# A change to a kernel

A Trainium2 kernel in raw Bass. Each change is traced through the code before it is run; then its result is given, and at the end why.

## The inputs

From the reference program:

~~~python
D_MODEL = 1024
BATCH = 1
SEQ = 256
DEPTH = 2
GRID_W = 64
CTX_LEN = 256
HEAD_DIM = 64
A_HEADS = 8
A_KV_HEADS = 2
B_HEADS = 8
NB_KH_MAX = 8
NB_KW = 16
C_HEADS = 16
C_KV_HEADS = 2
C_WINDOW = 128
Q_BLOCK = 128
D_FF = 2816
CONV_W = 3
ROPE_THETA = 10000.0
LN_EPS = 1e-5
RMS_EPS = 1e-6
NEG = -1e30
DN_ALPHA = (2 * DEPTH) ** 0.25
DN_BETA = (8 * DEPTH) ** -0.25
N_EVEN = (DEPTH + 1) // 2
N_ODD = DEPTH // 2
A_Q = A_HEADS * HEAD_DIM
A_KV = A_KV_HEADS * HEAD_DIM
B_W = B_HEADS * HEAD_DIM
EVEN_IN = A_Q + 2 * A_KV + 3 * B_W
EVEN_MIX = A_Q + B_W
C_Q = C_HEADS * HEAD_DIM
C_KV = C_KV_HEADS * HEAD_DIM
ODD_IN = C_Q + 2 * C_KV
ODD_MIX = C_Q
EPS = 1e-6
CONV_CH = 512
CONV_WIDTH = 31
N_HEADS = 8
V_DIM = 2 * HEAD_DIM
QK_W = N_HEADS * 2 * HEAD_DIM
ATTN_W = N_HEADS * V_DIM
ROPE_BASE = 10000.0
POOL_CH = 512
POOL_WINDOWS = (2, 4, 8, 16)
POOL_GROUP = POOL_CH // len(POOL_WINDOWS)
N_BRANCH = 3
D_FF_2 = -(-(8 * D_MODEL) // (3 * 256)) * 256
N_MOD = 6
COL_A = 0
def setup_inputs(seed=0):
    out = dict(first_inputs(seed))
    for name, value in second_inputs(seed + 1).items():
        if name != "x":
            out[name + "_2"] = value
    return out
def setup_inputs(seed=0):
    import zlib
    import numpy as np
    out = dict(_drawn_inputs(seed))
    spreads = {}
    factors = {'ctx': 4.601,
     'ada_b': 5.574,
     'ev_q_gain': 8.0,
     'ev_k_gain': 8.0,
     'ev_rpb': 8.0,
     'od_sink': 8.0,
     'ffn_conv_b': 8.0,
     'g_pre_mix_2': 6.291,
     'g_post_mix_2': 6.661,
     'b_gate_2': 8.0,
     'conv_b_2': 8.0,
     'conv_ln_g_2': 8.0,
     'conv_ln_b_2': 8.0,
     'lam_q1_2': 8.0,
     'lam_k1_2': 8.0,
     'lam_q2_2': 3.695,
     'lam_k2_2': 4.314,
     'subln_g_2': 8.0,
     'g_pre_ffn_2': 5.025,
     'g_post_ffn_2': 7.005}
    for name, (base, spread) in spreads.items():
        noise = np.random.default_rng([zlib.crc32(name.encode()), seed]).standard_normal(out[name].shape)
        drawn = base * np.exp(spread * noise) if base else spread * noise
        out[name] = __import__('jax').numpy.asarray(drawn.astype(out[name].dtype))
    for name, factor in factors.items():
        out[name] = (out[name] * factor).astype(out[name].dtype)
    return out
~~~

## The kernel

This version passes the check below. Parts that the changes do not touch are left out, as marked.

~~~python
from contextlib import ExitStack
import math
import numpy as np
import concourse.bass as bass
from concourse import mybir
F32 = mybir.dt.float32
F32R = mybir.dt.float32r
ALU = mybir.AluOpType
ACT = mybir.ActivationFunctionType
AX_X = mybir.AxisListType.X
P = 128
D = 1024
KC = D // P
S = 256
TOK = 2 * S
TT = TOK // P
HD = 64
FF = 2816
FC = FF // P
# ... lines 20 to 38 left out
    at, out = 0, {}
# ... lines 40 to 49 left out
C_COS, C_SIN, C_ONE, C_ID, C_ROT, C_HEAD, C_EDGE = 0, S, 2 * S, 2 * S + P, 2 * S + 2 * P, 2 * S + 3 * P, 2 * S + 4 * P
# ... lines 51 to 54 left out
ROOTS, NORMS, X_READS = 5, 4 * KC, 4 * KC
class Linear:
    def __init__(self, name, groups, tiles, n, emptied, kind="features", halved=True, source=None, first=0, skip=0):
        self.name, self.groups, self.tiles, self.n, self.kind, self.halved = name, groups, tiles, n, kind, halved
        self.emptied = emptied if isinstance(emptied, tuple) else (emptied, emptied)
        self.per = len(tiles)
        self.source, self.first, self.skip = source or name, first, skip
        self.step = 8 if name.startswith("branch") else RING if self.per == 1 else 2
    def tiles_of(self, g, j):
        return self.tiles[j]
    def halved_at(self, g):
        return self.halved
def plan_linears():
# ... lines 68 to 71 left out
    for l in range(2):
# ... lines 73 to 82 left out
        plan.append(Linear(f"mix1_{l}", 8, [8], n, "scalar"))
        plan += [Linear(f"up1_{l}", 2 * FC, [8], n, "vector"), Linear(f"down1_{l}", 8, DOWN, n, "scalar")]
    plan += [Linear(f"{k}_0_ctx", 8, [8], S, "scalar", source=f"{k}_0", first=S) for k in ("k", "v")]
    for l in range(2):
        n = TOK if l == 0 else S
        if l == 1:
            plan += [Linear(f"{k}_1_ctx", 8, [8], S, "scalar", source=f"{k}_1", first=S) for k in ("k", "v")]
        plan += [Linear(f"glu_{l}", 8, [8], n, ("scalar", "vector")), Linear(f"p_{l}", 4, [8], n, "scalar"),
                 Linear(f"q_{l}", 8, [8], n, "scalar")]
        plan += [Linear(f"{k}_{l}", 8, [8], S, "scalar") for k in ("k", "v")]
        plan += [Linear(f"gate_{l}_{i}", 8, [8], n, "scalar") for i in range(3)]
        plan += [
# ... lines 95 to 101 stand in the diff
        if l == 0:
            modulation(2, 1, 0)
        plan += [Linear(f"up2_{l}", 2 * FC, [8], n, ("scalar", "vector"))]
        if l == 0:
            plan += [Linear("down2_0", 4, DOWN, n, "scalar")]
            plan += [Linear(f"down2_0_{k}", 4, DOWN, S, "scalar", source="down2_0", first=first, skip=4)
                     for k, first in (("ctx", S), ("lat", 0))]
        else:
            plan += [Linear("down2_1", 8, DOWN, n, "scalar")]
    slab, emptied, last, half = 0, {"scalar": 0, "vector": 0}, {0: None, 1: None}, 0
# ... lines 112 to 114 left out
        L.empty0 = dict(emptied)
        L.before = dict(last)
# ... lines 117 to 124 left out
def build(nc, T):
    LIN, ORDER = plan_linears()
    ctx = ExitStack()
    with ctx:
        def sem(name):
            return ctx.enter_context(nc.semaphore(name))
        bank = [ctx.enter_context(nc.psum_tensor(f"bank{i}", [P, 512], F32)) for i in range(8)]
# ... lines 132 to 136 left out
        def view(name, at, words, dt=F32):
            return nc.alloc_sbuf_tensor_at(name, [P, words], dt, offset=at)
        def sb(name, words):
            return view(name, region(words), words)
        R_H, R_L = region(KC * TOK), region(KC * TOK)
        R_1, R_2, R_C = region(24 * TOK), region(24 * TOK), region(8 * TOK)
# ... lines 143 to 147 left out
        HF = view("h_space", R_H, KC * TOK)
        LF = view("l_space", R_L, KC * TOK)
        SC_ = view("conv_space", R_C, 8 * TOK)
        TMP_ = sb("tmp", 2 * TOK)
        RS_ = sb("rstd", TOK)
# ... lines 153 to 160 left out
        small = sb("small", 16)
        nsink = sb("minus_sink", 16)
        NS = 32
        smax = sb("smax", NS)
        ssum = sb("ssum", NS)
        srec = sb("srec", NS)
        ssink = sb("ssink", NS)
        assert where[0] <= nc.sbuf_usable_end
# ... lines 169 to 180 stand in the diff
        ROOT = [RS_[:, :], TMP_[:, 0:TOK]]
        VT = VT_[:, :].rearrange("p (t d) -> p t d", t=TT)
        MOD = mod[:, :].rearrange("p (k j s) -> p k j s", k=4, s=2)
        MDS = mods[:, :].rearrange("p (l k c s) -> p l k c s", l=2, k=4, s=2)
        UW = S + 2 * CONV_PAD
        U_ = BIG[:, 16 * TOK:16 * TOK + 4 * 2 * UW]
        U = U_.rearrange("p (c s n) -> p c s n", c=4, s=2)
        PW = S + 2 * POOL_PAD
        PADS = BIG[:, 0:12 * PW]
        PP = PADS[:, 0:8 * PW].rearrange("p (c s n) -> p c s n", c=4, s=2)
# ... lines 191 to 197 left out
        ONES, IDENT = con[:, C_ONE:C_ONE + P], con[:, C_ID:C_ID + P]
        ROT, HEADS = con[:, C_ROT:C_ROT + P], con[:, C_HEAD:C_HEAD + P]
        PROB = [HS[:, i, :] for i in range(6)]
        PROBT = [HS[:, 6 + i, :] for i in range(2)]
        PAIR_PROBT = PROBT + [SC[:, 2 + i, :] for i in range(2)]
        PAIR_SCORES = [bank[i] for i in (2, 3, 4, 1)]
        DIFF_SCORES = [bank[i] for i in (2, 3, 4, 0)]
        OUTB = bank[7]
        def vcol(layer, at, n=1):
# ... lines 207 to 209 left out
        emptied = {"scalar": sem("banks_emptied_by_scalar"), "vector": sem("banks_emptied_by_vector")}
# ... lines 211 to 213 left out
        silu_c, padded_clear, rows_clear, pick_ready = sem("silu_c_ready"), sem("padded_clear"), sem("mod_rows_clear"), sem("pick_ready")
        high_ready, low_ready = sem("weights_high_ready"), sem("weights_low_ready")
        t_ready, hh_ready = sem("values_to_halve"), sem("high_half_ready")
        half_ready = sem("scalar_streams_ready")
        h_ready = sem("both_halves_ready")
# ... lines 219 to 223 left out
        stat_done = sem("stat_done")
        root_ready = sem("root_ready")
        norm_ready = sem("normed_chunk_ready")
# ... lines 227 to 230 left out
        hsq_ready, hsum_done, hroot_ready, hnorm_done = sem("head_square"), sem("head_sum"), sem("head_root"), sem("head_norm")
        sc_done, nm_ready, ex_ready, pr_ready = sem("scores_done"), sem("max_ready"), sem("exp_ready"), sem("probs_ready")
        tr_done, pt_ready, pv_done, o_ready = sem("probs_turned"), sem("turned_copied"), sem("pv_done"), sem("o_ready")
        sig_ready, tap_ready = sem("sigmoid_ready"), sem("conv_centre_ready")
        hid_ready = sem("hidden_ready")
        conv_ready = sem("conv_ready")
# ... lines 237 to 243 stand in the diff
        tap_done = sem("filter_tap_done")
        value_turned, value_copied = sem("values_turned"), sem("values_copied")
        merge_step = sem("merge_sum_done")
        small_ready = sem("small_ready")
        class Own:
            def __init__(self, eng, s):
# ... lines 250 to 261 left out
        class At:
# ... lines 263 to 283 left out
            def halved(self, j):
# ... lines 285 to 300 left out
        def turns(eng, L, body, ahead=None, between=None):
            def group(at):
                if ahead is not None:
                    for j in range(L.per):
                        ahead(at.later(j + AHEAD_SLABS))
                        if between is not None:
                            between(at.g * L.per + j)
                if body is not None:
                    body(at)
            whole = L.groups // L.step
            whole = whole if whole > 3 else 0
            for g in range(L.step if whole else L.groups):
                group(At(L, g, g % L.step, None))
            if whole:
                with eng.Fori(1, whole - 1) as turn:
                    for u in range(L.step):
                        group(At(L, turn * L.step + u, u, turn))
                for g in range((whole - 1) * L.step, L.groups):
                    group(At(L, g, g % L.step, None))
        def begin(L, ahead):
            for k in range(AHEAD_SLABS):
                ahead((At(L, k // L.per, k // L.per, None), k % L.per))
        def streams(ap, ns):
            return ap.rearrange("p (s n) -> p s n", s=ns)
        def units_pair(qchunk, kchunk, chunk0, vcols, tiles, mask, sink, shared):
            out = []
            for c in range(8 if sink else 4):
                for qt in tiles:
# ... lines 329 to 331 left out
                    halves = [slice(HD * i, HD * i + HD) for i in range(2)]
                    out.append(dict(
# ... lines 334 to 339 left out
                        rows=halves, out=O[:, chunk0 + c, qt * P:(qt + 1) * P]))
            return out
        def units_diff(tiles):
            out = []
            for h in range(8):
                for qt in tiles:
# ... lines 346 to 349 left out
                    out.append(dict(subs=subs, T=keys.stop - keys.start, masks=None, diff=True, sink=None,
                                    v=[[VT[:, k0 + t, h * P:(h + 1) * P] for t in range((keys.stop - keys.start) // P)]],
                                    rows=[slice(0, P)], out=O[:, h, qt * P:(qt + 1) * P]))
# ... lines 353 to 379 left out
        for share, last in zip(TAP_SHARE, CONV_DONE):
# ... lines 381 to 383 left out
        def _(sp):
# ... lines 385 to 407 left out
        def _(pe):
            n = Tally()
            def linear(name, rhs, waits=(), extra=None, arriving=None, between=None):
# ... lines 411 to 425 left out
                def tile(at, j, i, kc):
# ... lines 427 to 429 left out
                    first, last = kc == 0, j == L.per - 1 and i == tiles - 1
                    if L.halved_at(at.u):
                        high, low = rhs(kc, at)
# ... lines 433 to 439 left out
                def arrived(kc):
                    pe.wait_ge(arriving[0], arriving[1] + kc + 1)
                def group(at):
# ... lines 443 to 458 left out
                    kc = 0
# ... lines 460 to 485 left out
            def mod_turn(name):
                space = MODS[name][1]
                n["rows"] += 1
                pe.wait_ge(rows_copied, n["rows"])
# ... lines 490 to 493 left out
            def stat(src, chunks, width, ready, b):
# ... lines 495 to 498 left out
                ins.then_inc(stat_done, 1)
            def rope(chunk, after):
# ... lines 501 to 504 left out
                pe.matmul(bank[2 + n["rope"] % 2][:, 0:S], ROT, chunk, start=True, stop=True).then_inc(rope_mm, 1)
            def value_turn(src, last, tiles):
                n["value"] += 1
                j = n["value"]
                pe.wait_ge(emptied["scalar"], last)
# ... lines 510 to 514 left out
            def values_by_token(name, spaces, beside=None):
                L = LIN[name]
                at, tiles = L.empty0["scalar"], L.n // P
                def extra(g):
# ... lines 519 to 524 left out
            def attend(name):
                units, beside = ATT[name], BESIDE[name]
                diff = units[0]["diff"]
                sets = 1 if diff else 2
                banks, probt = (DIFF_SCORES, PROBT) if diff else (PAIR_SCORES, PAIR_PROBT)
# ... lines 530 to 536 left out
                def turn(u):
                    for i in range(sets):
                        k = sets * u + i
# ... lines 540 to 542 left out
                        src = PROB[(2 * u + 2 - sets + i) % 6]
                        for t in range(units[u]["T"] // P):
                            ins = pe.transpose(bank[5 + k % 2][:, t * P:(t + 1) * P], src[:, t * P:(t + 1) * P], IDENT)
                        ins.then_inc(tr_done, 1)
                def values(u):
                    pe.wait_ge(pt_ready, t0 + sets * (u + 1))
                    if u0 + u:
                        pe.wait_ge(o_ready, u0 + u)
                    unit = units[u]
# ... lines 552 to 560 stand in the diff
                for u in range(len(units)):
                    if u + AHEAD < len(units):
                        scores(u + AHEAD)
                    for k in range(u * slabs // len(units), (u + 1) * slabs // len(units)):
                        if k == 16:
                            pe.wait_ge(rows_copied, n["rows"] + 1)
                        mod_slab(beside[k // 16], k % 16)
# ... lines 568 to 571 left out
                if not diff:
                    pe.wait_ge(rows_copied, n["rows"] + 2)
# ... lines 574 to 579 left out
            def chunk_ready(count=KC):
                n["h"] += count
                return [(h_ready, n["h"])]
# ... lines 583 to 601 left out
            pe.wait_ge(silu_c, 1)
# ... lines 603 to 607 left out
            for l in range(2):
                w = TOK if l == 0 else S
                if l == 0:
                    linear("ev_qk", of_h(TOK), arriving=coming())
                    def head_norm(g):
# ... lines 613 to 615 left out
                        pe.matmul(bank[6 + g % 2][:, :], HEADS, QK[:, 8 + g, :], start=True, stop=True).then_inc(hsum_done, 1)
# ... lines 617 to 626 left out
                else:
# ... lines 628 to 634 left out
                    pe.wait_ge(emptied["scalar"], LIN["od_q"].empty0["scalar"] + 8)
# ... lines 636 to 667 left out
            for l in range(2):
                w = TOK if l == 0 else S
                linear(f"glu_{l}", of_h(w), arriving=coming())
                linear(f"p_{l}", of_h(w))
                linear(f"q_{l}", of_h(w))
                eq, ek = (LIN[f"{k}_{l}"].empty0["scalar"] for k in ("q", "k"))
                linear(f"k_{l}", of_h(LIN[f"k_{l}"].n), extra=lambda g: rope(QK[:, g, 0:S], (emptied["scalar"], eq + g + 1)))
                values_by_token(f"v_{l}", VALUES2,
                                lambda g: rope(QK[:, 8 + g, 0:S], (emptied["scalar"], ek + g + 1)))
                for i in range(3):
                    linear(f"gate_{l}_{i}", of_h(w), extra=lambda g: conv_norm(8 * i + g, l, w))
# ... lines 679 to 699 stand in the diff
                for part in beside:
                    stored()
                linear(f"out_{l}", of_h(w), arriving=coming())
                if l == 0:
                    mod_rows("2_1_0", range(3))
                else:
                    mod_rows("2_1_2", range(3))
                stat(lambda c: QK[:, 8, 0:w], 1, w, presum, 3)
# ... lines 708 to 711 left out
                stat(lambda c: QK[:, 8 + c, 0:w], KC, w, sq_ready, 3)
# ... lines 713 to 732 left out
        def _(act):
            n = Tally()
            def ahead(what):
# ... lines 736 to 740 left out
                nc.scalar.copy(wh[:, cols], raw[:, cols]).then_inc(high_ready, 1)
            def products(name, body, between=None):
                turns(act, LIN[name], body, ahead, between)
# ... lines 744 to 758 left out
            def values_by_token(name, spaces, beside=None, between=None):
                L = LIN[name]
                tiles, first = L.n // P, L.first // P
                def turned(c):
# ... lines 763 to 765 left out
                    nc.scalar.copy(VT[:, first:first + tiles, c * P:(c + 1) * P], src).then_inc(value_copied, 1)
                def one(at):
                    act.wait_ge(slab_done, at.full())
                    nc.scalar.copy(spaces[at.g % 2][:, 0:L.n], bank[at.u % 2][:, 0:L.n]).then_inc(emptied["scalar"], 1)
# ... lines 770 to 775 left out
            def mod_copy(name):
                L, (b, space, _) = LIN["mod" + name], MODS[name]
                act.wait_ge(slab_done, At(L, 3, 1, None).full())
                nc.scalar.copy(space[:, 0:256], bank[b][:, 0:256]).then_inc(rows_copied, 1)
            def gated(name, k, gate, ns, beside=None):
                def one(at):
# ... lines 782 to 784 left out
                    for s in range(ns):
                        cols = slice(s * S, s * S + S)
                        ins = nc.scalar.activation(TMP[:, at.u % 2, cols], bank[at.u % 2][:, cols], ACT.Copy,
                                                   scale=MOD[:, k, bass.ds(at.g + gate, 1), s])
# ... lines 789 to 793 left out
            def squares(src, dst, count, ready, done=sq_ready):
                for c in range(count):
                    n[ready] += 1
                    act.wait_ge(ready, n[ready])
                    nc.scalar.activation(dst(c), src(c), ACT.Square).then_inc(done, 1)
            def root(b, w, scale, eps, first=0):
                n["stat"] += 1
                act.wait_ge(stat_done, n["stat"])
                nc.scalar.activation(RS_[:, first:first + w], bank[b][:, 0:w], ACT.Sqrt, scale=scale,
                                     bias=small[:, eps:eps + 1]).then_inc(root_ready, 1)
            def high(dst, src, count, w, ready=None):
                for c in range(count):
# ... lines 806 to 808 left out
                    nc.scalar.copy(dst(c)[:, 0:w], src(c)[:, 0:w]).then_inc(hh_ready, 1)
# ... lines 810 to 812 left out
            def modulate(l, k, kind, shift, ns, rooted, L=None, before=None):
                mine = range(ns) if rooted else range(ns - 1)
                for step in range(KC + 2):
# ... lines 816 to 818 left out
                    if 0 <= c < KC and len(mine):
# ... lines 820 to 826 left out
                        for s in mine:
                            cols = slice(s * S, s * S + S)
                            src = O[:, c, cols] if rooted else X[:, c, cols]
                            ins = nc.scalar.activation(O[:, c, cols], src, ACT.Identity, scale=MDS[:, l, kind, c, s:s + 1],
                                                       bias=MOD[:, k, shift + c, s:s + 1])
# ... lines 832 to 843 left out
            def gain(ln, vl, c, w):
                n["norm"] += 1
                act.wait_ge(norm_ready, n["norm"])
                nc.scalar.activation(X[:, c, 0:w], X[:, c, 0:w], ACT.Identity, scale=vcol(vl, V1["ln_g"] + 8 * ln + c),
                                     bias=vcol(vl, V1["ln_b"] + 8 * ln + c)).then_inc(x_ready, 1)
# ... lines 849 to 857 left out
            def modulated(l, k, c, s):
# ... lines 859 to 861 left out
                nc.scalar.activation(O[:, c, cols], O[:, c, cols], ACT.Identity, scale=MDS[:, l, 0, c, s:s + 1],
                                     bias=MOD[:, k, c, s:s + 1]).then_inc(half_ready, 1)
# ... lines 864 to 874 left out
            def attend(name, finish, vl=0):
                units, beside = ATT[name], BESIDE[name]
                diff = units[0]["diff"]
                sets = 1 if diff else 2
                banks, probt = (DIFF_SCORES, PROBT) if diff else (PAIR_SCORES, PAIR_PROBT)
                half = len(units) // len(beside)
                j0, u0, t0 = n["sub"], n["unit"], n["turned"]
                def exps(u):
                    unit = units[u]
                    for i in range(2):
# ... lines 885 to 892 left out
                        nc.scalar.activation(PROB[j % 6][:, 0:unit["T"]], banks[j % 4][:, 0:unit["T"]], ACT.Exp,
                                             bias=m,
                                             accum_out=ssum[:, j % NS:j % NS + 1]).then_inc(ex_ready, 1)
                def copy(u):
                    w = units[u]["T"]
                    for i in range(sets):
                        k = sets * u + i
                        act.wait_ge(tr_done, t0 + k + 1)
                        if u >= 2:
                            act.wait_ge(pv_done, u0 + u - 1)
                        nc.scalar.copy(probt[k % len(probt)][:, 0:w], bank[5 + k % 2][:, 0:w]).then_inc(pt_ready, 1)
# ... lines 904 to 929 left out
            for l in range(2):
                w, ns = (TOK, 2) if l == 0 else (S, 1)
                n["layer"] = l
                if l == 0:
# ... lines 934 to 938 left out
                    def head_root(g):
# ... lines 940 to 942 left out
                        nc.scalar.activation(RS_[:, :], bank[6 + g % 2][:, :], ACT.Sqrt, scale=1.0 / HD,
                                             bias=small[:, 1:2]).then_inc(hroot_ready, 1)
# ... lines 945 to 971 left out
                def silu_last(u, count):
                    act.wait_ge(emptied["vector"], count)
                    nc.scalar.activation(SC[:, u, 0:w], SC[:, u, 0:w], ACT.Silu).then_inc(sig_ready, 1)
                def high_last(f, u, count):
                    act.wait_ge(prod_ready, count)
                    nc.scalar.copy(FH[:, bass.ds(f - 1, 1), 0:w], SC[:, u:u + 1, 0:w]).then_inc(fh_ready, 1)
                def conv3(at):
# ... lines 979 to 982 left out
                    nc.scalar.activation(SC[:, at.u, 0:w], bank[at.u % 2][:, 0:w], ACT.Identity,
                                         scale=vcol(l, at.g + (V1["conv_w"] + 2 * FC)),
                                         bias=vcol(l, at.g + V1["conv_b"])).then_inc(tap_ready, 1)
# ... lines 986 to 998 left out
            def squares_centred(first):
                for c in range(first, first + 4):
                    n[cent_ready] += 1
                    act.wait_ge(cent_ready, n[cent_ready])
                    nc.scalar.activation(O[:, c, 0:S], X[:, c, 0:S], ACT.Square).then_inc(pool_sq, 1)
# ... lines 1004 to 1035 left out
            def conv_norm(g, l, w):
# ... lines 1037 to 1043 left out
                elif step == 6:
                    for c in range(4):
                        n["norm"] += 1
                        act.wait_ge(norm_ready, n["norm"])
                        nc.scalar.activation(CV[:, c, 0:w], CV[:, c, 0:w], ACT.Silu, scale=vcol(l, V2["conv_ln_g"] + c),
                                             bias=vcol(l, V2["conv_ln_b"] + c)).then_inc(silu_c, 1)
            for l in range(2):
# ... lines 1051 to 1064 left out
                def gate(first, i):
                    def one(at):
                        act.wait_ge(slab_done, at.full())
                        nc.scalar.activation(G[:, at.g + first, 0:w], bank[at.u % 2][:, 0:w], ACT.Sigmoid,
                                             bias=vcol(l, at.g + (V2["b_gate"] + first))).then_inc(emptied["scalar"], 1)
                        conv_norm(8 * i + at.g, l, w)
                    return one
                for i in range(3):
                    if i == 1:
                        act.wait_ge(pool_ready, 4 * (l + 1))
                    elif i == 2:
                        act.wait_ge(conv_ready, 4 * (l + 1))
                    products(f"gate_{l}_{i}", gate(GATES[i], i))
                def scaled(at):
                    act.wait_ge(slab_done, at.full())
                    nc.scalar.activation(PM[:, at.g, 0:w], bank[at.u % 2][:, 0:w], ACT.Copy,
# ... lines 1081 to 1097 stand in the diff
                products(f"merge_{l}", merged)
                n["merge"] += 16
                plain(f"out_{l}", QK[:, 0:8, :], QK[:, 8:16, :])
                root(3, w, 1.0 / D, 1)
                for c in range(KC):
                    act.wait_ge(x_ready, X_READS + 24 * l + c + 1)
                    nc.scalar.activation(QK[:, 8 + c, 0:w], X[:, c, 0:w], ACT.Square).then_inc(sq_ready, 1)
                L = LIN[f"up2_{l}"]
                root(3, w, 1.0 / D, 1)
# ... lines 1107 to 1111 left out
                def high_hidden(f, u, count):
                    act.wait_ge(emptied["vector"], count)
                    nc.scalar.copy(FH[:, bass.ds(f - 1, 1), 0:w], SC[:, u:u + 1, 0:w]).then_inc(fh_ready, 1)
                def silu_half(at):
                    f = at.over(2)
                    if at.u % 2 == 0:
# ... lines 1118 to 1120 left out
                        nc.scalar.activation(SC[:, at.u, 0:w], bank[0][:, 0:w], ACT.Silu).then_inc(emptied["scalar"], 1)
# ... lines 1122 to 1138 left out
        def _(dve):
# ... lines 1140 to 1142 left out
            def ahead(what):
# ... lines 1144 to 1146 left out
                dve.wait_ge(high_ready, at.halved(j))
                cols = slice(at.slot(j), at.slot(j) + at.L.tiles_of(at.u, j) * P)
                v.tensor_tensor(wl[:, cols], raw[:, cols], wh[:, cols].bitcast(F32), ALU.subtract).then_inc(low_ready, 1)
            def products(name, body=None, between=None):
                turns(dve, LIN[name], body, ahead, between)
            def mod_store(name):
# ... lines 1153 to 1159 left out
                rows = slice(16 * i, 16 * i + 16)
# ... lines 1161 to 1179 left out
            def low(dst, src, highs, count, w):
                for c in range(count):
                    n["hh"] += 1
                    dve.wait_ge(hh_ready, n["hh"])
                    v.tensor_tensor(dst(c)[:, 0:w], src(c)[:, 0:w], highs(c)[:, 0:w].bitcast(F32),
                                    ALU.subtract).then_inc(h_ready, 1)
            def modulate(l, k, kind, shift, ns, rooted, L=None, before=None):
                lag = 2 if before is not None else 0
                w = ns * S
                for step in range(KC + lag + 2):
# ... lines 1190 to 1205 left out
                    if c >= 0:
                        n["hh"] += 1
                        dve.wait_ge(hh_ready, n["hh"])
# ... lines 1209 to 1228 left out
            def inverse(w, first=0):
                n["root"] += 1
                n["stat"] += 1
                dve.wait_ge(root_ready, n["root"])
                own.link(v.reciprocal(RS_[:, first:first + w], RS_[:, first:first + w]))
# ... lines 1234 to 1272 left out
            def attend(name, lam=None, finish=None, opens=None):
# ... lines 1274 to 1276 left out
                def maxima(u):
                    unit = units[u]
# ... lines 1279 to 1292 left out
                def normalise(u):
                    unit = units[u]
# ... lines 1295 to 1356 left out
            for l in range(2):
# ... lines 1358 to 1407 left out
                def low_last(f, u, count):
                    dve.wait_ge(fh_ready, count)
                    v.tensor_tensor(FL[:, bass.ds(f - 1, 1), 0:w], SC[:, u:u + 1, 0:w],
                                    FH[:, bass.ds(f - 1, 1), 0:w].bitcast(F32), ALU.subtract).then_inc(hid_ready, 1)
                def conv3(at):
# ... lines 1413 to 1415 left out
                    v.scalar_tensor_tensor(y[:, :, 1:S], u[:, :, 0:S - 1], vcol(l, at.g + V1["conv_w"]),
                                           y[:, :, 1:S], ALU.mult, ALU.add).then_inc(tap_left, 1)
                    dve.wait_ge(tap_left, at.g + (n["tap"] + 1))
                    v.scalar_tensor_tensor(y[:, :, 0:S - 1], u[:, :, 1:S], vcol(l, at.g + (V1["conv_w"] + 4 * FC)),
                                           y[:, :, 0:S - 1], ALU.mult, ALU.add).then_inc(emptied["vector"], 1)
# ... lines 1421 to 1476 left out
            for l in range(2):
                w, ns = (TOK, 2) if l == 0 else (S, 1)
                minus_lam = small[:, 10 + l:11 + l]
                def unit(at):
                    if at.u % 2:
# ... lines 1482 to 1484 left out
                        v.tensor_tensor(U[:, i, 0:ns, CONV_PAD:CONV_PAD + S], streams(bank[1][:, 0:w], ns),
                                        streams(TMP[:, i % 2, 0:w], ns), ALU.mult).then_inc(emptied["vector"], 1)
                products(f"glu_{l}", unit)
                dve.wait_ge(emptied["vector"], LIN[f"glu_{l}"].empty0["vector"] + 4)
                def cvs(c):
                    return streams(CV[:, c, 0:w], ns)
                for c in range(4):
                    v.tensor_scalar(cvs(c), U[:, c, 0:ns, 0:S], vcol(l, V2["conv_w"] + c * CONV_TAPS),
                                    vcol(l, V2["conv_b"] + c), ALU.mult, ALU.add).then_inc(tap_done, 1)
# ... lines 1494 to 1508 left out
                def conv_norm(g):
# ... lines 1510 to 1514 left out
                    elif step == 2:
                        dve.wait_ge(conv_ready, 4 * (l + 1))
                        centre(CV, 4, w, 1.0 / 512)
                    elif step == 5:
                        inverse(w)
                    elif step == 6:
                        normed(CV, 4, w)
# ... lines 1522 to 1527 stand in the diff
                    dve.wait_ge(slab_done, at.full())
                    t = G[:, space, 0:w]
                    v.tensor_tensor(t, bank[at.u % 2][:, 0:w], t, ALU.mult).then_inc(emptied["vector"], 1)
                    if space == c:
                        return
# ... lines 1533 to 1550 stand in the diff
                def merge(at):
                    gate_product(at, at.g, at.g + 8)
                    if at.g:
                        low_merged(at.g - 1)
                products(f"merge_{l}", merge)
                low_merged(7)
                n["merge"] += 16
                products(f"out_{l}")
                inverse(w)
                for c in range(KC + 1):
                    if c < KC:
                        own.inc(v.tensor_tensor(QK[:, c, 0:w], QK[:, c, 0:w], RS_[:, 0:w], ALU.mult))
# ... lines 1563 to 1576 left out
                def low_last(f, u, count):
                    dve.wait_ge(fh_ready, count)
                    v.tensor_tensor(FL[:, bass.ds(f - 1, 1), 0:w], SC[:, u:u + 1, 0:w],
                                    FH[:, bass.ds(f - 1, 1), 0:w].bitcast(F32), ALU.subtract).then_inc(hid_ready, 1)
                def hidden(at):
                    f = at.over(2)
                    if at.u % 2:
# ... lines 1584 to 1586 left out
                        dve.wait_ge(emptied["scalar"], f + (at.L.empty0["scalar"] + 1))
                        v.tensor_tensor(SC[:, at.u - 1, 0:w], bank[1][:, 0:w], SC[:, at.u - 1, 0:w],
                                        ALU.mult).then_inc(emptied["vector"], 1)
# ... lines 1590 to 1608 left out
        def _(pool):
# ... lines 1610 to 1617 left out
            pool.wait_ge(h_ready, 1)
# ... lines 1619 to 1641 left out
            def sum_squares(name, sq):
                L = LIN[name]
                acc = sq[:, 0, 0:L.n]
                for c in range(1, KC):
                    pool.wait_ge(emptied["scalar"], L.empty0["scalar"] + c + 1)
# ... lines 1647 to 1679 left out
            for l in range(2):
                if l == 1:
                    pool.wait_ge(h_ready, 4 * KC)
                    pool.dma_start(X[:, :, S:TOK], T["ctx2"]).then_inc(ctx_in, 16)
                    two_sums(HS, slice(S, TOK), pool_sq, lambda c: c + 1)
                sum_rows(l, 16 * l)
                sum_rows(l, 16 * l + 8)
                if l == 1:
                    two_sums(O, slice(0, S), pool_sq, lambda c: KC + c + 1)
                    square_rows(slice(0, S), X_READS - KC)
                pool.wait_ge(x_ready, 16 * (l + 1))
# ... lines 1691 to 1697 stand in the diff
                    pool.wait_ge(emptied["scalar"], L.empty0["scalar"] + i + 1)
                    src, width, last = PP[:, i, 0:ns, :], PW, 1
                    for d in range(i + 1):
                        dst = (PT0, PT1)[d % 2][:, 0:ns, :]
                        width -= last
                        own.link(g.tensor_tensor(dst[:, :, 0:width], src[:, :, 0:width], src[:, :, last:last + width], ALU.add))
                        src, last = dst, 2 * last
                    half = POOL_WINDOWS[i] // 2
                    win = src[:, :, POOL_PAD - half:POOL_PAD - half + S]
                    out = streams(PM[:, i, 0:ns * S], ns)
                    own.link(g.tensor_scalar(out, win, 1.0 / POOL_WINDOWS[i], None, ALU.mult))
                    for e in range(2):
                        cols = slice(0, POOL_PAD) if e == 0 else slice(S - POOL_PAD, S)
# ... lines 1711 to 1714 left out
                    g.tensor_tensor(out, out, PP[:, i, 0:ns, POOL_PAD:POOL_PAD + S], ALU.subtract).then_inc(pool_ready, 1)
# ... lines 1716 to 1734 left out
def kernel(**inputs):
# ... lines 1736 to 1792 left out
        for i, first in enumerate(GATES):
# ... lines 1794 to 1817 left out
    for i in range(P):
        low = i % half < half // 2
        rot[i + half // 2 if low else i - half // 2, i] = -1.0 if low else 1.0
    head = np.kron(np.eye(2), np.ones((HD, HD)))
# ... lines 1822 to 1829 left out
    first = np.clip(col - 8, 0, GRID_W - 16)
# ... lines 1831 to 1845 left out
~~~

## The check

Each version is built for the chip and then run in the instruction-level simulator with its race detector on. The run must end, and the outputs must be finite and agree with the reference within bounds. A version can fail by a data race, a semaphore race, a deadlock, NaN or inf, wrong values, a read of memory that it has not written, or a refusal by the build. The simulator fills memory that was never written with NaN and refuses most reads of bytes that still belong to an earlier tile. The race detector takes semaphore waits and drains, with what follows from them, as order. Queue order serves between TensorE's matmuls and transposes, except in the row-tile case below; on another engine it does not order a compute instruction's write after an earlier compute instruction's read, whatever the distance. It also counts as data races, when nothing orders them, two engines on one PSUM bank and 32-partition quadrant, reads included; two matmuls from different row tiles of one tiling mode into one bank and quadrant; and two Pool instructions in which different Q7 cores both read or both write the same 16 partitions, the cores being counted from each operand's start partition. A wait on an engine's compute instruction covers its earlier compute instructions. Most reads of SBUF or PSUM bytes last written under another tensor's name are refused, padding included.

## Change 1, to the kernel above

~~~diff
--- before.py
+++ after.py
@@ -95,7 +95,7 @@
                  Linear(f"group_{l}", 4, [1], n, "scalar", halved=False)]
         modulation(2, l, *((1, 2) if l == 0 else (1,)))
         plan += [
-                 Linear(f"branch_{l}", 16, [4], n, "vector", halved=False),
+                 Linear(f"branch_{l}", 16, [4], n, "vector"),
                  Linear(f"merge_{l}", 8, [8], n, "vector"), Linear(f"out_{l}", 8, [8], n, "scalar")]
         if l == 1:
             modulation(2, 1, 2)
@@ -169,12 +169,13 @@
         HH_, HL_ = view("h_high", R_H, KC * TOK, F32R), view("h_low", R_L, KC * TOK, F32R)
         FH_, FL_ = view("f_high", R_1, FC * TOK, F32R), view("f_low", R_2, FC * TOK, F32R)
         OHL = view("o_halves", R_2, 16 * TOK, F32R)
+        CL_ = view("conv_low", R_C, 8 * TOK, F32R)
         wh, wl = view("w_high", R_WH, RING * SLAB * P, F32R), view("w_low", R_W, RING * SLAB * P, F32R)
         def chunks(t, c):
             return t[:, :].rearrange("p (c n) -> p c n", c=c)
         X, QK, G, SC = chunks(X_, KC), chunks(QK_, 16), chunks(BIG, 24), chunks(SC_, 8)
         HH, HL, FH, FL, OH = chunks(HH_, KC), chunks(HL_, KC), chunks(FH_, FC), chunks(FL_, FC), chunks(OHL, 16)
-        HS, O = chunks(HF, KC), chunks(LF, KC)
+        HS, O, CL = chunks(HF, KC), chunks(LF, KC), chunks(CL_, 8)
         CV, PM = SC[:, 0:4, :], SC[:, 4:8, :]
         TMP = chunks(TMP_, 2)
         VALUES1, VALUES2 = [SC[:, i, :] for i in range(2)], [G[:, 22 + i, :] for i in range(2)]
@@ -237,7 +238,8 @@
         pad_ready, pool_ready = sem("pads_ready"), sem("pooled_ready")
         bias_ready = sem("bias_ready")
         lam_ready, lam_exp = sem("lam_ready"), sem("lam_exp")
-        sub_sq = sem("subln_square")
+        sub_sq, sub_root, sub_inverse = sem("subln_square"), sem("subln_root"), sem("subln_inverse")
+        diagonal_ready, head_turned = sem("head_diagonal_ready"), sem("head_turned_and_scaled")
         out_sem = sem("out_stored")
         act_own, dve_own = sem("act_own"), sem("dve_own")
         tap_left = sem("conv_left_tap_done")
@@ -552,9 +554,11 @@
                     last = unit["T"] // P - 1
                     for t in range(last + 1):
                         for i, rows in enumerate(unit["rows"]):
-                            ins = pe.matmul(OUTB[rows, 0:P], unit["v"][i][t],
-                                            probt[(sets * u + i) % len(probt)][:, t * P:(t + 1) * P],
-                                            start=(t == 0), stop=(t == last))
+                            p = probt[(sets * u + i) % len(probt)][:, t * P:(t + 1) * P]
+                            if diff:
+                                ins = pe.matmul(OUTB[:, 0:P], p, unit["v"][i][t], start=(t == 0), stop=(t == last))
+                            else:
+                                ins = pe.matmul(OUTB[rows, 0:P], unit["v"][i][t], p, start=(t == 0), stop=(t == last))
                     ins.then_inc(pv_done, 1)
                 for u in range(AHEAD):
                     scores(u)
@@ -679,21 +683,30 @@
                 n["pool"] += 4
                 linear(f"group_{l}", lambda kc, at: PM[:, at.g, 0:w], [(pool_ready, n["pool"])])
                 g4 = LIN[f"group_{l}"]
-                pe.wait_ge(root_ready, ROOTS + 15 * l + 2)
+                pe.wait_ge(root_ready, ROOTS + 8 * l + 2)
                 pe.wait_ge(emptied["scalar"], g4.empty0["scalar"] + 4)
                 attend(f"diff_{l}")
-                def head_sum(h):
-                    pe.wait_ge(sub_sq, 8 * l + h + 1)
-                    if h >= 2:
-                        pe.wait_ge(root_ready, ROOTS + 15 * l + 2 + h - 1)
-                    pe.matmul(bank[2 + h % 2][:, 0:w], ONES, QK[:, h, 0:w], start=True, stop=True).then_inc(stat_done, 1)
-                head_sum(0)
                 pe.wait_ge(o_ready, n["unit"])
                 beside = BESIDE[f"diff_{l}"]
                 pe.wait_ge(rows_copied, n["rows"] + len(beside))
-                linear(f"branch_{l}", lambda kc, at: (CV, PM)[at.g % 2][:, kc, 0:w],
-                       [(silu_c, 1 + 4 * (l + 1)), (emptied["scalar"], g4.empty0["scalar"] + 4)],
-                       extra=lambda g: head_sum((g + 1) // 2) if g % 2 and g < 15 else None)
+                halves = chunk_ready()[0][1]
+                def head(g):
+                    if g == 0:
+                        pe.wait_ge(h_ready, halves)
+                    if g % 2 == 0:
+                        return
+                    h = g // 2
+                    pe.wait_ge(diagonal_ready, 8 * l + h + 1)
+                    if h > 1:
+                        pe.wait_ge(h_ready, halves + h - 1)
+                    for t in range(w // P):
+                        cols = slice(t * P, t * P + P)
+                        ins = pe.matmul(bank[2 + h % 2][:, cols], O[:, h, cols], QK[:, 8 + h, cols], start=True, stop=True)
+                    ins.then_inc(head_turned, 1)
+                def branch_halves(kc, at):
+                    c = 4 * (at.g % 2) + kc
+                    return HH[:, c, 0:w], CL[:, c, 0:w]
+                linear(f"branch_{l}", branch_halves, [(h_ready, halves - 4)], extra=head)
                 for part in beside:
                     mod_turn(part)
                 linear(f"merge_{l}", lambda kc, at: (OH[:, kc, 0:w], OH[:, 8 + kc, 0:w]), arriving=coming())
@@ -1081,17 +1094,41 @@
                                          scale=vcol(l, at.g + V2["pool_scale"])).then_inc(emptied["scalar"], 1)
                 products(f"group_{l}", scaled)
                 def square_out(h):
-                    nc.scalar.activation(QK[:, h, 0:w], O[:, h, 0:w], ACT.Square).then_inc(sub_sq, 1)
+                    for t in range(w // P):
+                        cols = slice(t * P, t * P + P)
+                        nc.scalar.activation(QK[:, h, cols], O[:, h, cols], ACT.Square,
+                                             accum_out=ssink[:, 4 * h + t:4 * h + t + 1]).then_inc(sub_sq, 1)
+                def diagonal(h):
+                    for t in range(w // P):
+                        cols, r = slice(t * P, t * P + P), srec[:, 4 * h + t:4 * h + t + 1]
+                        ins = nc.scalar.activation(QK[:, 8 + h, cols], IDENT, ACT.Copy, scale=r)
+                    ins.then_inc(diagonal_ready, 1)
+                def high_branch(first):
+                    for c in range(first, first + 4):
+                        nc.scalar.copy(HH[:, c, 0:w], SC[:, c, 0:w]).then_inc(hh_ready, 1)
                 attend(f"diff_{l}", square_out)
+                act.wait_ge(silu_c, 1 + 4 * (l + 1))
+                high_branch(0)
+                begin(LIN[f"branch_{l}"], ahead)
+                act.wait_ge(emptied["scalar"], LIN[f"group_{l}"].empty0["scalar"] + 4)
+                high_branch(4)
                 act.wait_ge(o_ready, n["unit"])
                 for h in range(7 - l, 8):
                     square_out(h)
-                for h in range(8):
-                    root(2 + h % 2, w, 1.0 / P, 1)
-                    n["norm"] += 1
-                    act.wait_ge(norm_ready, n["norm"])
-                    nc.scalar.copy(OH[:, h, 0:w], O[:, h, 0:w]).then_inc(hh_ready, 1)
-                begin(LIN[f"merge_{l}"], ahead)
+                act.wait_ge(sub_sq, (32, 48)[l])
+                nc.scalar.activation(smax[:, :], ssink[:, :], ACT.Sqrt, scale=1.0 / P, bias=small[:, 1:2]).then_inc(sub_root, 1)
+                act.wait_ge(sub_inverse, l + 1)
+                diagonal(0)
+                def scaled_head(at):
+                    h = at.g // 2
+                    if at.g % 2 == 0:
+                        return
+                    act.wait_ge(head_turned, 8 * l + h + 1)
+                    nc.scalar.activation(OH[:, h, 0:w], bank[2 + h % 2][:, 0:w], ACT.Copy,
+                                         scale=small[:, 12:13]).then_inc(hh_ready, 1)
+                    if h < 7:
+                        diagonal(h + 1)
+                products(f"branch_{l}", scaled_head)
                 def merged(at):
                     act.wait_ge(merge_step, n["merge"] + 8 + at.g + 1)
                     nc.scalar.copy(HH[:, at.g, 0:w], G[:, at.g, 0:w]).then_inc(hh_ready, 1)
@@ -1522,6 +1559,11 @@
                 for i in range(3):
                     products(f"gate_{l}_{i}", lambda at: conv_norm(8 * i + at.g))
                 attend(f"diff_{l}", minus_lam)
+                low(lambda c: CL[:, c, :], lambda c: SC[:, c, :], lambda c: HH[:, c, :], 4, w)
+                begin(LIN[f"branch_{l}"], ahead)
+                low(lambda c: CL[:, 4 + c, :], lambda c: SC[:, 4 + c, :], lambda c: HH[:, 4 + c, :], 4, w)
+                dve.wait_ge(sub_root, l + 1)
+                v.reciprocal(srec[:, :], smax[:, :]).then_inc(sub_inverse, 1)
                 def low_merged(c):
                     low(lambda _: HL[:, c, :], lambda _: G[:, c, :], lambda _: HH[:, c, :], 1, w)
                 def gate_product(at, c, space):
@@ -1533,18 +1575,18 @@
                     dve.wait_ge(*at.emptied())
                     m = G[:, c, 0:w]
                     v.tensor_tensor(m, m, t, ALU.add).then_inc(merge_step, 1)
+                def low_head(h):
+                    n["hh"] += 1
+                    dve.wait_ge(hh_ready, n["hh"])
+                    v.scalar_tensor_tensor(OH[:, 8 + h, 0:w], bank[2 + h % 2][:, 0:w], small[:, 12:13],
+                                           OH[:, h, 0:w].bitcast(F32), ALU.mult, ALU.subtract).then_inc(h_ready, 1)
                 def branch(at):
                     h = at.g // 2
                     gate_product(at, h, h + 16 * (at.g % 2))
-                    if at.g % 2 == 0:
-                        inverse(w)
-                        v.scalar_tensor_tensor(O[:, h, 0:w], O[:, h, 0:w], small[:, 12:13], RS_[:, 0:w],
-                                               ALU.mult, ALU.mult).then_inc(norm_ready, 1)
-                    else:
-                        low(lambda _: OH[:, 8 + h, :], lambda _: O[:, h, :], lambda _: OH[:, h, :], 1, w)
-                turns(dve, LIN[f"branch_{l}"], branch)
-                n["norm"] += 8
-                begin(LIN[f"merge_{l}"], ahead)
+                    if at.g % 2 == 0 and h:
+                        low_head(h - 1)
+                products(f"branch_{l}", branch)
+                low_head(7)
                 for part in BESIDE[f"diff_{l}"]:
                     mod_store(part)
                 dve.wait_ge(merge_step, n["merge"] + 8)
@@ -1691,7 +1733,7 @@
                 pool.dma_start(vec[:, l * NV:l * NV + NV2], T["vecs2"][l]).then_inc(vec_in, 16)
             for l in range(2):
                 ns = 2 - l
-                pool.wait_ge(h_ready, 8 * KC + 5 * KC * l)
+                pool.wait_ge(h_ready, 8 * KC + 6 * KC * l)
                 g.memset(PADS, 0.0).then_inc(pad_ready, 1)
                 L = LIN[f"p_{l}"]
                 for i in range(4):
~~~

### Trace

1. Hunks in order.
   - Plan: `branch_{l}` becomes halved (wh/wl slabs).
   - Views: `CL_` "conv_low" F32R on `R_C`, the bytes of `SC_`; no growth.
   - Semaphores: `sub_root`, `sub_inverse`, `diagonal_ready`, `head_turned`.
   - PE values: for diff, the operands swap, so `OUTB` is token by feature.
   - PE branch: `head_sum` goes, `head(g)` comes on banks 2/3; the constant 15 becomes 8; rhs is HH and CL.
   - Act: squares with `accum_out` into `ssink`, a Sqrt into `smax`, diagonals in QK 8..15, copies into HH 0..7, scaled heads into OH.
   - DVE: lows into CL, a reciprocal into `srec`, `low_head`.
   - Pool: `5 * KC` becomes `6 * KC`.

2. Arithmetic of the turned heads. The Trainium skill's TensorE page says a matmul gives `lhsT.T @ rhs`. With `p` [key, query] stationary and V [key, feature] moving, `OUTB` is [query, feature]. The accumulated square over the free dim is therefore a per-token sum. `head` computes `O[:, h, cols]` transposed times a diagonal of 1/rms, giving [feature, token] scaled per token. `small[:, 12:13]` then scales per feature, as the removed line did. The values are right.

3. Statistics columns. For l=0, 8 heads times 4 tiles write all 32 columns of `ssink`, and `sub_sq` reaches 32. For l=1, 8 times 2 gives 48. `(32, 48)[l]` matches. At l=1 columns 4h+2 and 4h+3 keep layer 0's finite sums and are not used. Next, `smax` is overwritten after `act.wait_ge(o_ready, n["unit"])`, so the attention's readers are done. `srec` is written after `sub_root`, which follows that wait. Both close.

4. `h_ready` counts. CL adds 8 per layer, so `5 * KC` to `6 * KC` is right. PE takes `halves = chunk_ready()[0][1]`; the first four CL chunks are at `halves - 4`, the rest at `halves` in `head(0)`. Does `coming()` for merge line up? The next 8 increments come from `low_head`, with OH high before low. For bank reuse, `head` with h=2 waits `halves + 1`, which is `low_head(0)`; h=7 waits `halves + 6`, which is `low_head(5)`, the previous user of bank 3. `low_head` waits `hh_ready` from the act read, so both readers are covered. Closed.

5. Cycle through the branch, by hand. At g=1 PE waits `diagonal_ready` 1, from `diagonal(0)` before the loop, and increments `head_turned`. Act scales head 0 and issues `diagonal(1)`. At g=2 DVE runs `gate_product`, then `low_head(0)`. A middle trip, g=9: h=4, PE waits `diagonal_ready` 5, issued after scaled head 3. At g=15 the last diagonal is 7, and `low_head(7)` follows the loop. No cycle among these.

6. CL over SC. `low` reads `SC[:, c]` and writes `CL[:, c]` at the same addresses, element for element in one fp32 two-source instruction. PE then reads under the name CL. Printed later uses of SC in `silu_half` write SC first. Both halves of act's input come after silu_c and the group's `emptied["scalar"]`. This closes on the printed lines.

7. `high_branch` over the attention's scratch. `HH` and `HS` are both on `R_H`: `PROB = [HS[:, i, :] for i in range(6)]`, `PROBT = [HS[:, 6 + i, :] for i in range(2)]`. Are PROB's readers done when `high_branch(0)` writes HH 0..3? Act's last `copy` waits the last `tr_done`, so the final transpose has read PROB, and DVE came before that through its probabilities. These four close.

8. HH 6 and 7 are PROBT. For l=0 the units are 0..31; unit 31 uses `probt[1]`, HS 7. Act's `copy(31)` waits `tr_done` and `pv_done` at `u0 + 30`, which is units 0..29, then writes HS 7 and raises `pt_ready`. Only then may PE's `values(31)` start: `pe.wait_ge(pt_ready, t0 + sets * (u + 1))`; it reads HS 7 for up to four key tiles. Act goes on: `act.wait_ge(silu_c, ...)` and `act.wait_ge(emptied["scalar"], ...)`. Both semaphores are raised by act itself, in `conv_norm` and `scaled`, before the attention. Then `high_branch(4)` writes HH 4..7. The wait that would cover `values(31)`, `act.wait_ge(o_ready, n["unit"])`, stands after `high_branch(4)`.

9. Does anything between order it? `begin(LIN["branch"], ahead)` waits for weight slabs. Ahead's body is left out. Slots come free through earlier slabs; the latest slabs before branch are the modulation's, which PE issues within `for u` ahead of the left-out lines, and the last one falls at u=31. `values(31)` needs `turn(31)`, and branch's own slabs come only after PE's `o_ready` wait, so no earlier slab covers `values(31)`. The finish calls cover heads 0..6 for l=0, since `range(7 - l, 8)` leaves head 7 for later. So nothing printed orders act's write of HH 7 after PE's read of HS 7. That is a data race, in layer 0 already, unless the tail of act's `attend` (left out) waits for the last PV; the separate `o_ready` wait after it suggests it does not.

10. The constant 15 to 8. Eight `root(...)` calls per layer go, and the new Sqrt raises `sub_root`, so 15 should fall to 7 if 15 was exact. Is it exact? Two roots are printed after `out_{l}`; the rest are left out. If 15 was exact, PE at l=1 waits `ROOTS + 10` with only `ROOTS + 9` ever raised before the attention, a hang. If 15 had slack of one, 8 is met. The lines that decide are left out; either way this lies in layer 1, after step 9's place.

11. Other operands. `scalar_tensor_tensor` in `low_head` takes one PSUM tensor, one SBUF tensor and a [P, 1] scalar, which is legal. Act's read of bank 2/3 and DVE's read are ordered by `hh_ready`; PE's next write by step 4.

12. Weighing. Step 9 comes first, in layer 0, and rests on printed waits: HH 7 is rewritten with no order after the last PV read of PROBT. Step 10 is a possible hang later. The forecast is a data race, with a hang in layer 1 as the next possibility.

Verdict before the run: it fails with a data race (chance of passing: 13 in 100).

### Result

The version failed with a data race.

~~~text
RaceCondition: Single-core race (core 0)
WRITE(h_high_72) without proper synchronization with prior op READ(h_space_53) which is PE instruction #7824, but this WRITE is only synchronized with PE instructions through #7823.
Prior Instruction I-9087 :  PE Matmult wait:S[o_ready]>=78 out=[dt.float32@bank7_set:[[512, 128], [1, 128]]] in=[dt.float32@v_tokens_52_set+2944:[[4096, 128], [1, 128]], dt.float32@h_space_53_set+3072:[[4096, 128], [1, 128]]] start_tensor_calc=True stop_tensor_calc=False tile_size=(128, 128) tile_position=(0, 0) 
Current Instruction I-17721 : ACT TensorCopy out=[dt.float32r@h_high_72_set+3072:[[4096, 128], [1, 512]]] in=[dt.float32@conv_space_55_set+3072:[[4096, 128], [1, 512]]]  update:S[high_half_ready]++1
~~~

## Trying a fix

Steps 8 and 9 found it. ACT's write at h_high+3072 is HH 6, chunk 3072/512; PE matmul #7824 still reads PROBT[0] there, before step 8's HS 7. Swap `high_branch(4)` behind `o_ready`. Step 10's constant likely needs 7; the following `emptied` wait still covers ACT's roots.

~~~diff
--- before.py
+++ after.py
@@ -684,5 +684,5 @@
                 linear(f"group_{l}", lambda kc, at: PM[:, at.g, 0:w], [(pool_ready, n["pool"])])
                 g4 = LIN[f"group_{l}"]
-                pe.wait_ge(root_ready, ROOTS + 8 * l + 2)
+                pe.wait_ge(root_ready, ROOTS + 7 * l + 2)
                 pe.wait_ge(emptied["scalar"], g4.empty0["scalar"] + 4)
                 attend(f"diff_{l}")
@@ -1112,6 +1112,6 @@
                 begin(LIN[f"branch_{l}"], ahead)
                 act.wait_ge(emptied["scalar"], LIN[f"group_{l}"].empty0["scalar"] + 4)
+                act.wait_ge(o_ready, n["unit"])
                 high_branch(4)
-                act.wait_ge(o_ready, n["unit"])
                 for h in range(7 - l, 8):
                     square_out(h)
~~~

The last `o_ready` follows every PV read of PROBT, so HH 6 and HH 7 are then free. DVE raises it inside `attend`, before its lows wait for the high copies, so no cycle appears. The 7 only weakens a wait that `emptied["scalar"]` backs up. The remaining risk is a second fault in the new heads or a left-out count that still includes the eight removed roots. Chance of passing: 64 in 100.

The patched version passed the check.

The pass confirms that `o_ready` before `high_branch(4)` orders the copies after the last PV reads; the patched version was not run on a chip. It cures the race, giving up overlap of copies 4..7 with the last outputs' work; `pv_done` for the last unit would order enough. The 7 rests on a guess at left-out roots and was not tested alone, so a hang with 8 is unproven.

## Why change 1 failed

The deciding rule, from the check and the message, is that a write needs semaphore order after another engine's earlier read. Before the change this stretch wrote no HH; its first writes into the halves came after the `o_ready` wait.

A chip would be exposed too: the Trainium skill's architecture page says engines synchronize only through semaphores, and unsynced access is a real hazard.

The trace in hindsight. Step 8 decided it, with step 9. The trace named unit 31 on HS 7; the message names HS 6, which by the same count is unit 30's. That is the same missing wait, with a different first pair.

Step 9 left open the ahead body and the tail of act's `attend`; the message settles that neither orders unit 30. Step 10 rested on left-out roots. The patched version has `ROOTS + 7 * l + 2` and passes, so 7 is reached in layer 1; a hang with 8 is likely, but was not run.

To carry over. When a change writes a buffer whose bytes also hold attention scratch, count which units the writer's last wait covers: a wait for `u0 + u - 1` at the last u leaves the final two units' reads open, so order the write after the last product that reads those bytes.
